# A change to a kernel

A Trainium2 kernel in raw Bass. Each change is traced through the code before it is run; then its result is given, and at the end why.

## The inputs

From the reference program:

~~~python
D_MODEL = 2048
BATCH = 1
SEQ = 512
DEPTH = 1
PLE_DIM = 256
D_CONV = D_MODEL // 2
CONV_K = 3
D_REC = D_MODEL // 2
HG_HEAD_DIM = 128
HG_HEADS = D_REC // HG_HEAD_DIM
HG_VDIM = D_REC // HG_HEADS
CHUNK = 64
EPS = 1e-6
LB_FLOOR = 1e-30
IN_SPLITS = [D_CONV, D_CONV, D_CONV, D_CONV,
             D_REC, D_REC, D_REC, D_REC,
             D_MODEL, D_MODEL]
IN_COLS = sum(IN_SPLITS)
ATTN_WIDTH = D_MODEL // 2
HEAD_DIM_ATTN = 128
N_HEADS_ATTN = ATTN_WIDTH // HEAD_DIM_ATTN
DILATION_PATTERNS = ((128, 1), (512, 4), (2048, 16))
RET_WIDTH = D_MODEL // 2
N_HEADS_RET = 4
RET_V_DIM = RET_WIDTH // N_HEADS_RET
RET_QK_DIM = RET_V_DIM // 2
RET_CHUNK = 128
MIX_WIDTH = ATTN_WIDTH + RET_WIDTH
IN_SPLIT_SIZES = (ATTN_WIDTH, ATTN_WIDTH, ATTN_WIDTH, ATTN_WIDTH,
                  N_HEADS_RET * RET_QK_DIM, N_HEADS_RET * RET_QK_DIM, RET_WIDTH, RET_WIDTH)
IN_PROJ_WIDTH = sum(IN_SPLIT_SIZES)
NORM_EPS = 1e-6
MASK_VALUE = -1e30
_drawn_inputs = setup_inputs
def setup_inputs(seed=0):
    out = dict(first_inputs(seed))
    for name, value in second_inputs(seed + 1).items():
        if name != "x":
            out[name + "_2"] = value
    return out
def setup_inputs(seed=0):
    import zlib
    import numpy as np
    out = dict(_drawn_inputs(seed))
    spreads = {}
    factors = {'norm_mix_g': 3.964,
     'hg_norm_g': 8.0,
     'ple_norm_g': 8.0,
     'final_norm_g': 2.703,
     'norm_gain_2': 8.0,
     'b_ada_2': 3.572,
     'final_gain_2': 2.844}
    for name, (base, spread) in spreads.items():
        noise = np.random.default_rng([zlib.crc32(name.encode()), seed]).standard_normal(out[name].shape)
        drawn = base * np.exp(spread * noise) if base else spread * noise
        out[name] = __import__('jax').numpy.asarray(drawn.astype(out[name].dtype))
    for name, factor in factors.items():
        out[name] = (out[name] * factor).astype(out[name].dtype)
    return out
~~~

## The kernel

This version passes the check below. Parts that the changes do not touch are left out, as marked.

~~~python
from collections import deque
import numpy as np
import concourse.bass as bass
from concourse import mybir
F32 = mybir.dt.float32
F32R = mybir.dt.float32r
F16 = mybir.dt.float16
U16 = mybir.dt.uint16
ALU = mybir.AluOpType
ACT = mybir.ActivationFunctionType
S = 512
D = 2048
# ... lines 13 to 29 left out
class Signal:
    def __init__(self, nc, name, by=1):
        self.sem, self.by, self.n, self.at = nc.alloc_semaphore(name), by, 0, {}
    def step(self, *events):
        self.n += self.by
        for e in events:
            assert e not in self.at, e
            self.at[e] = self.n
        return self.by
# ... lines 39 to 41 left out
    def wait_ge(self, signal, value):
        if self.met.get(signal, 0) < value:
            self.e.wait_ge(signal.sem, value)
            self.met[signal] = value
# ... lines 46 to 49 left out
def write_out(programs):
    asked = {name: None for name in programs}
    moved = True
    while programs and moved:
        moved = False
        for name in list(programs):
            while True:
                q = asked[name]
                if q is not None and q[1] not in q[0].at:
                    break
                moved = True
                try:
                    asked[name] = programs[name].send(None if q is None else q[0].at[q[1]])
# ... lines 63 to 79 left out
def idle(n):
    for _ in range(n):
        yield
class Turns:
    def __init__(self):
        self.chores, self.specials, self.pace, self.owed = deque(), deque(), 1.0, 0.0
# ... lines 86 to 90 left out
    def after_step(self):
        yield from self.piece(self.chores)
        self.owed += self.pace
# ... lines 94 to 102 left out
class Feed:
    def __init__(self, part):
        self.part, self.n = part, 0
    def upto(self, n):
        while self.n < n:
            self.n += 1
            yield from to_pause(self.part)
GROUPS = []
def _plan():
    cg, bg, xa, za, q, fl, iv, og = [1024 * i for i in range(8)]
    ga, gb = 8192, 10240
# ... lines 114 to 120 left out
    for name, w, nk, c in (("ga", "w_in", 16, ga), ("gb", "w_in", 16, gb), ("wa", "w_a", 8, 0), ("wb", "w_b", 8, 0)):
# ... lines 122 to 139 left out
FIRST = {}
UNITS = []
for _name, _w, _r, _nk, _c in GROUPS:
    FIRST[_name] = len(UNITS)
    for _k in range(0, _nk, 2):
        _row = _r + (_k + 8) % 16 * 128 if _name[0] == "out" else _r + _k * (64 if _name[0] in ("ga", "gb") else 128)
# ... lines 146 to 148 left out
KEPT = range(FIRST["out", 3], FIRST["out", 3] + NKEPT)
LASTU = range(FIRST["out", 3], len(UNITS))
KORDER = list(range(8, 16)) + list(range(8))
SEVEN = range(FIRST["ga", 0], FIRST["wa", 0])
# ... lines 153 to 159 stand in the diff
        return k + 1
    return min(n + AHEAD if n or k else 0, len(UNITS) - 1) + 1
def lo_upto(n, k):
    return hi_upto(n, k) if n < 2 else min(hi_upto(n, k), n + AHEAD + k % 2)
# ... lines 164 to 167 left out
def build(nc, xT, pT, vec, logits, cst, masks, ident, w_in, w_a, w_b, w_o, w_gate, w_proj,
# ... lines 169 to 171 left out
    T, A, V, G, Y = (Engine(e) for e in (nc.tensor, nc.scalar, nc.vector, nc.gpsimd, nc.sync))
    base = 16512
    def sb(name, shape, dt, at):
        return nc.alloc_sbuf_tensor_at(name, [128] + shape, dt, offset=base + at)
# ... lines 176 to 186 left out
    VV = sb("V", [NVEC], F32, C0 + 3072)
# ... lines 188 to 190 left out
    W0 = C0 + 3680 + 4 * NVEC
    KEPT_H = sb("KEPT_H", [NKEPT, 2, 512], F32R, W0 + 32768)
    KEPT_L = sb("KEPT_L", [NKEPT, 2, 512], F32R, W0 + 53248)
    GB = sb("GB", [2, 512], F32, W0 + 90112)
    GN = sb("GN", [512], F32, W0 + 94208)
    def high_of(m):
# ... lines 197 to 204 stand in the diff
    TXH = sb("TXH", [3, 8, 256], F32R, W0)
    TXL = sb("TXL", [3, 8, 256], F32R, W0 + 49152)
    OUT7 = [sb(f"OUT7_{u}", [4, 512], F32, W0 + 32768 + 8192 * u) for u in range(2)]
    def sums_of(m):
        n = m - SEVEN[0]
# ... lines 210 to 212 left out
    def split_free(m):
        if m in SEVEN:
            n = m - SEVEN[0]
            if n < 2:
                return [(xlo, ("t2", 7))]
            return [(dense, ("unit", m - 3 if n > 2 else SEVEN[0] - 1))]
        if m - SEVEN[-1] in (1, 2, 3):
            return [(dense, ("unit", SEVEN[-2])), (lo, SEVEN[-1])]
        if m in KEPT:
            return [(xlo, ("y", KORDER[-1])), (side, ("ao", 7))]
        if m in LASTU:
            return [(dense, ("unit", KEPT[0] - 1))]
        return [(dense, ("unit", m - NSPL))] * (m >= NSPL)
# ... lines 226 to 232 left out
    bank = [nc.alloc_psum_tensor(f"bank{i}", [128, 512], F32) for i in range(8)]
    dense = Signal(nc, "dense_matmuls")
# ... lines 235 to 238 left out
    xlo = Signal(nc, "operand_lo")
# ... lines 240 to 245 left out
    ld = {name: Signal(nc, f"load_{name}", 16) for name in
          ("vec", "log", "idn", "msk", "x0", "x1", "x2", "x4", "x7", "x11", "w0", "ya0", "ya1", "ya2", "ya3", "o", "sga0",
           "sga1", "sga2", "sga3", "sgb", "xt0", "xt1", "xt2", "xt3", "p", "cst",
           "ada0", "ada1", "ada2", "ada3", "ada4", "ada5", "ada6", "c0", "c1", "x3_0", "x3_1", "x3_2", "x3_3", "gate", "gain")}
# ... lines 250 to 264 left out
    def take(n, low, high):
        got = [b for b in age if shared[0] or low <= b < high][:n]
# ... lines 267 to 278 left out
    def pe_dense(name, xh, xl, ready, swap=False, kmap=None, fed=False, cols=slice(0, 512)):
        nk = NK[name]
        mine = take(4, 0, NDENSE)
        banks[name] = mine
        gone = [held[b] for b in mine]
        for i, b in enumerate(mine):
            held[b] = (free_by(name), (name, i))
        for k in range(nk):
            n = FIRST[name] + k // 2
            wh, wl = high_of(n), low_of(n)
            if fed and k == 0:
                work = [(0, i, (j,)) for j in range(3) for i in range(4)]
            elif fed and k == 1:
                work = [(1, i, (0, 1, 2)) for i in range(4)]
            else:
                work = [(k - k % 2 + j, i + k % 2 * 2, (0, 1, 2)) for i in range(2) for j in range(2)]
            for q, i, parts in work:
                kk = kmap[q] if kmap else q
                b = mine[i]
                c = slice(i * 128, i * 128 + 128)
                if swap:
                    pairs = [(xh[:, kk, c], wh[:, q % 2]), (xl[:, kk, c], wh[:, q % 2]),
                             (xh[:, kk, c], wl[:, q % 2])]
                else:
                    pairs = [(wh[:, q % 2, c], xh[:, kk]), (wh[:, q % 2, c], xl[:, kk]),
                             (wl[:, q % 2, c], xh[:, kk])]
                for j in parts:
                    l, r = pairs[j]
                    if j == 0:
                        T.wait_ge(hi, (yield hi, n if n or q else "first"))
                        T.wait_ge(xhi, (yield xhi, (ready, kk)))
                        if q == 0 and gone[i]:
                            T.wait_ge(gone[i][0], (yield gone[i]))
                    if j == 1:
                        T.wait_ge(xlo, (yield xlo, (ready, kk)))
                    if j == 2:
                        T.wait_ge(lo, (yield lo, n if n or q else "first"))
                    first, final = q == 0 and j == 0, q == nk - 1 and j == 2
                    ins = nc.tensor.matmul(bank[b][:, cols], l, r[:, cols], start=first, stop=final)
                    done = [(name, i)] * (j == 2 and q == nk - 1)
                    done += [("unit", n)] * (j == 2 and k % 2 == 1 and (q, i) == work[-1][:2])
                    if done:
                        ins.then_inc(dense.sem, dense.step(*done))
            if name[0] == "z" and k == 15:
                pe_turns.rest(2)
            yield from pe_turns.after_step()
    made = {"hi": 0, "lo": 0, "load": 0}
    def act_dense(name, feed=None, ahead=2):
        for k in range(NK[name]):
            n = FIRST[name] + k // 2
            while made["hi"] < hi_upto(n, k):
# ... lines 330 to 341 left out
                if m in SEVEN:
                    u = (m - SEVEN[0]) % 3
                    nc.scalar.copy(WH7[u][:, 0:3], raw_blocks(m)[:, 0:3]).then_inc(hi.sem, hi.step(("plain", m)))
                    A.wait_ge(dve, (yield dve, ("s4", m)))
                    nc.scalar.copy(WH7[u][:, 3:7], sums_of(m)[:, :, :]).then_inc(hi.sem, hi.step(m))
# ... lines 347 to 411 left out
    def load_unit():
# ... lines 413 to 415 left out
        if m >= NRAW:
            Y.wait_ge(lo, (yield lo, m - NRAW))
            if 0 <= m - NRAW - FIRST["qr", 0] < 8:
                Y.wait_ge(dve, (yield dve, ("bq", 2 * (m - NRAW - FIRST["qr", 0]) + 1)))
# ... lines 420 to 445 left out
    def seven_pe(name):
        mine = take(7, 0, 8)
        banks[name] = mine
        gone = [held[b] for b in mine]
        for i, b in enumerate(mine):
            held[b] = (ev_d if i else ev_a, (name, i))
        for u in range(8):
# ... lines 453 to 455 left out
            T.wait_ge(xlo, (yield xlo, ("t2", u)))
            for i, which in enumerate(PRODUCTS):
                right_high, right_low = token_block(which, u)
                made_by = ("plain", n) if SLOT[which] < 3 else n
                T.wait_ge(hi, (yield hi, made_by))
                T.wait_ge(lo, (yield lo, made_by))
                if u == 0 and gone[i]:
                    T.wait_ge(gone[i][0], (yield gone[i]))
# ... lines 464 to 479 left out
    def seven_out_dve(name):
        out = OUT7[gate_index(name) % 2]
        product = {which: bank[banks[name][i]][:, :].rearrange("p (j t) -> p j t", j=2) for i, which in enumerate(PRODUCTS)}
        at = {which: (name, i) for i, which in enumerate(PRODUCTS)}
        V.wait_ge(ev_a, (yield ev_a, at["11"]))
        V.wait_ge(dense, (yield dense, at["s2"]))
        nc.vector.tensor_tensor(quarter(out, 1, 0), product["s2"], quarter(out, 0, 0), ALU.subtract
                                ).then_inc(ev_d.sem, ev_d.step(at["s2"]))
        nc.vector.tensor_tensor(quarter(out, 0, 0), quarter(out, 0, 0), product["12"], ALU.add
                                ).then_inc(ev_d.sem, ev_d.step(at["12"]))
        V.wait_ge(dense, (yield dense, at["s1"]))
        V.wait_ge(ev_d, (yield ev_d, at["s2"]))
        nc.vector.tensor_tensor(quarter(out, 0, 1), quarter(out, 1, 0), product["s1"], ALU.add
                                ).then_inc(ev_d.sem, ev_d.step((name, "u4")))
        nc.vector.tensor_tensor(quarter(out, 1, 0), quarter(out, 1, 0), product["s3"], ALU.subtract
                                ).then_inc(ev_d.sem, ev_d.step(at["s3"]))
        V.wait_ge(ev_d, (yield ev_d, at["s3"]))
        nc.vector.tensor_tensor(quarter(out, 1, 1), quarter(out, 1, 0), product["s1"], ALU.add
                                ).then_inc(ev_d.sem, ev_d.step(at["s1"]))
        V.wait_ge(dense, (yield dense, at["s4"]))
        nc.vector.tensor_tensor(quarter(out, 0, 1), product["s4"], quarter(out, 0, 1), ALU.subtract
                                ).then_inc(ev_d.sem, ev_d.step(at["s4"]))
        V.wait_ge(dense, (yield dense, at["22"]))
        nc.vector.tensor_tensor(quarter(out, 1, 0), quarter(out, 1, 0), product["22"], ALU.subtract
                                ).then_inc(ev_d.sem, ev_d.step(at["22"]))
# ... lines 505 to 525 left out
    def token_sums_dve():
# ... lines 527 to 530 left out
        def split(k):
# ... lines 532 to 534 left out
            nc.vector.tensor_tensor(TXL[:, :, k], HF[k % 2][:, 3:6], TXH[:, :, k].bitcast(F32), ALU.subtract
                                    ).then_inc(xlo.sem, xlo.step(("t", k)))
        def split_second(k):
            V.wait_ge(xhi, (yield xhi, ("t2", k)))
            nc.vector.tensor_tensor(XL[:, k, SECOND_HALF], T2[:, k], XH[:, k, SECOND_HALF].bitcast(F32),
                                    ALU.subtract).then_inc(xlo.sem, xlo.step(("t2", k)))
        for u in range(8):
            t = HF[u % 2]
            if u > 1:
                V.wait_ge(xlo, (yield xlo, ("t", u - 2)))
# ... lines 545 to 567 left out
    def token_sums_act():
        yield from idle(7)
        A.wait_ge(dve, (yield dve, ("o", 7)))
        def split_second(k):
            A.wait_ge(dense, (yield dense, ("unit", FIRST["og", 1] + k // 2)))
# ... lines 573 to 586 left out
    def weight_sums_dve(m):
        blocks, sums = raw_blocks(m), sums_of(m)
        V.wait_ge(raw[m % NRAW], (yield raw[m % NRAW], m))
        if m - SEVEN[0] == 2:
            V.wait_ge(dense, (yield dense, ("unit", SEVEN[0] - 1)))
        elif m - SEVEN[0] in (0, 1):
            V.wait_ge(xlo, (yield xlo, ("t", 7)))
# ... lines 594 to 603 left out
    def ones_sum(out, src, event=None, start=True, stop=True):
# ... lines 605 to 649 left out
    YA = sb("YA", [8, 512], F32, W0 + 49152)
# ... lines 651 to 663 left out
    ATD = AT[:, :].rearrange("p (c x) -> p c x", x=128)
# ... lines 665 to 685 left out
    def feed_raw_dve():
        V.wait_ge(ld["vec"], (yield ld["vec"], 0))
        for k in range(16):
            V.wait_ge(xhi, (yield xhi, ("raw", k)))
            nc.vector.scalar_tensor_tensor(
                out=XL1[:, k], in0=X0[:, k], scalar=vcol("mix_g", k), in1=XH1[:, k].bitcast(F32),
                op0=ALU.mult, op1=ALU.subtract).then_inc(xlo.sem, xlo.step(("raw", k)))
# ... lines 693 to 706 left out
    def feed_h_dve():
        for k in range(17):
            if k < 16:
                V.wait_ge(dve, (yield dve, ("r0", "r")))
                V.wait_ge(xhi, (yield xhi, ("raw", k)))
                V.wait_ge(xlo, (yield xlo, ("raw", k)))
                nc.vector.tensor_tensor(X0[:, k], X0[:, k], R0[:, :], ALU.mult
                                        ).then_inc(dve.sem, dve.step(("nrm", k)))
            if k > 0:
                V.wait_ge(xhi, (yield xhi, ("h", k - 1)))
                nc.vector.scalar_tensor_tensor(
                    out=XL[:, k - 1], in0=X0[:, k - 1], scalar=vcol("mix_g", k - 1),
                    in1=XH[:, k - 1].bitcast(F32), op0=ALU.mult, op1=ALU.subtract
                    ).then_inc(xlo.sem, xlo.step(("h", k - 1)))
# ... lines 721 to 775 left out
    def forget_act(half):
        c0 = 4 * half
        yield
        if not half:
            yield from idle(5)
            A.wait_ge(xlo, (yield xlo, ("h", 7)))
# ... lines 782 to 831 left out
    def forget_dve(half):
# ... lines 833 to 835 left out
        else:
            V.wait_ge(dve, (yield dve, ("r0", "r")))
            V.wait_ge(xhi, (yield xhi, ("h", 3)))
            V.wait_ge(xlo, (yield xlo, ("h", 3)))
        for i in range(4):
            V.wait_ge(dense, (yield dense, (("fl", half), i)))
            src = bank[banks["fl", half][i]][:, :]
            if half:
                nc.vector.tensor_copy(LF[:, i], src).then_inc(ev_d.sem, ev_d.step((("fl", half), i)))
# ... lines 845 to 1021 left out
    def hgrn_dve(i, hh):
        half = hh // 4
        lf, kk, q, r = LF[:, i], KK[:, i], Q[:, i], RR[:, :]
        def take_diagonal():
# ... lines 1026 to 1032 left out
            for y in range(0, 128, 32):
                rows = slice(y, y + 32)
                msk = MASK[rows, 0, rows].unsqueeze(1).broadcast_to([32, 4, 32])
                src = b[rows, 0:192].rearrange("p (c t) -> p c t", c=4)[:, :, 0:32]
                ins = nc.vector.copy_predicated(ATD[rows, :, rows], msk, src)
            ins.then_inc(dve.sem, dve.step(("take", hh, 0)))
        def take_pairs():
# ... lines 1040 to 1042 left out
            for y in range(0, 128, 32):
                rows = slice(y, y + 32)
                msk = MASK[rows, 1, y + 1:y + 32:2].unsqueeze(1).broadcast_to([32, 4, 16])
                src = b[rows, 0:192].rearrange("p (c t) -> p c t", c=4)[:, :, 32:48]
                ins = nc.vector.copy_predicated(ATD[rows, :, y + 1:y + 32:2], msk, src)
            ins.then_inc(dve.sem, dve.step(("take", hh, 1)))
        def take_within(lev):
            h = 1 << (lev - 1)
            at = 256 if lev in (3, 5) else 0
            src = bank[banks["prod", hh, lev]][:, at:at + 256].rearrange("p (c n x) -> p c n x", c=4, x=h)
# ... lines 1053 to 1057 left out
        def take_across(lev):
# ... lines 1059 to 1062 left out
            for odd in range(2):
                for p in range(2):
                    if lev == 6:
                        y, rows, cols, at = 64 * p + 32 * odd, slice(64 * p, 64 * p + 32), 64 * p + 32, 0
                    else:
                        y, rows, cols, at = 64 * odd + 32 * p, slice(32 * p, 32 * p + 32), 64, 64
                    src = b[y:y + 32, at:at + 2 * w].rearrange("p (c t) -> p c t", c=2)
                    dst = ATD[rows, odd::2, cols:cols + w]
# ... lines 1071 to 1184 left out
    def hgrn_sp(hh):
        yield from idle(7)
        yield from turn_keys(Y, nc.sync, hh, keys_turned, BLOCKS[:8])
        yield
        yield from idle(8)
        yield from turn_head(Y, nc.sync, hh, o_turned, BLOCKS[:8])
        yield
    YH = sb("YH", [8, 512], F32R, W0)
    YL = sb("YL", [8, 512], F32R, W0 + 16384)
# ... lines 1194 to 1196 left out
    ASX = [sb(f"ASX{u}", [4, 512], F32, W0 + at) for u, at in enumerate((81920, 32768, 24576))]
# ... lines 1198 to 1200 left out
    ya_dram = nc.dram_tensor("ya_dram", [128, 8, 512], F32, kind="Internal").ap()
    o_dram = nc.dram_tensor("o_dram", [128, 8, 512], F32, kind="Internal").ap()
    gates_dram = nc.dram_tensor("gates_dram", [128, 32, 512], F32, kind="Internal").ap()
    def conv_dve(half):
        for i in range(4):
            j = 4 * half + i
            V.wait_ge(ev_d, (yield ev_d, (("xa", half), i)))
            nc.vector.tensor_scalar(YA[:, j], CGB[:, i, 0:512], vcol("conv", j), None, ALU.mult
                                    ).then_inc(dve.sem, dve.step(("conv0", j)))
            V.wait_ge(dve, (yield dve, ("conv0", j)))
            nc.vector.scalar_tensor_tensor(out=YA[:, j], in0=CGB[:, i, 1:513], scalar=vcol("conv", 8 + j),
                                           in1=YA[:, j], op0=ALU.mult, op1=ALU.add
# ... lines 1213 to 1215 left out
            nc.vector.scalar_tensor_tensor(out=YA[:, j], in0=CGB[:, i, 2:514], scalar=vcol("conv", 16 + j),
                                           in1=YA[:, j], op0=ALU.mult, op1=ALU.add
# ... lines 1218 to 1232 left out
    def silu_dve(name, dst, ready=()):
        for i in range(4):
# ... lines 1235 to 1239 left out
            if name[0] == "og":
# ... lines 1241 to 1243 left out
                nc.vector.scalar_tensor_tensor(out=dst[i], in0=dst[i], scalar=vcol("hg_g", j), in1=tmp,
                                               op0=ALU.mult, op1=ALU.mult).then_inc(dve.sem, dve.step(("silu", name, i)))
            else:
                V.wait_ge(ready[i][0], (yield ready[i]))
# ... lines 1248 to 1269 stand in the diff
    M_MADE = [(dve, ("m", j)) for j in range(16)]
    def load_c(q):
        nc.sync.dma_start(c_row(q), crow[:, 512 * q:512 * q + 512].partition_broadcast(128)
# ... lines 1273 to 1275 left out
    def ada_row(n):
        u = n % NADA
        return AST[:, u] if u < 3 else ASX[sum(n >= z for z in ADA_ZONES)][:, u - 3]
    def ada_loaded(n):
        return ld[f"ada{n % NADA}"]
    def load_ada(n):
        if n >= NADA:
            Y.wait_ge(dve, (yield dve, ("ada", n - NADA)))
        if n >= ADA_ZONES[0]:
            Y.wait_ge(xlo, (yield xlo, ("o", 7)))
        if n >= ADA_ZONES[1]:
            Y.wait_ge(dense, (yield dense, (("wa", 3), 3)))
        nc.sync.dma_start(ada_row(n), w_ada[n]).then_inc(ada_loaded(n).sem, ada_loaded(n).step(n))
    def ada_sp():
        Y.wait_ge(dense, (yield dense, ("unit", SEVEN[-1])))
        load_c(0)
        for n in range(NADA):
# ... lines 1293 to 1295 left out
        for n in range(NADA, 192):
            yield from load_ada(n)
            if n in (48 + NADA, 96 + NADA):
                load_c(n // 48 + 1)
            yield
    def c_act(q):
        A.wait_ge(ld[f"c{q % 2}"], (yield ld[f"c{q % 2}"], q))
        if q:
            A.wait_ge(dve, (yield dve, ("c", q - 1)))
        else:
            A.wait_ge(dve, (yield dve, ("silu", ("og", 1), 3)))
# ... lines 1307 to 1312 stand in the diff
            yield
    def c_dve(q):
# ... lines 1315 to 1320 stand in the diff
            V.wait_ge(ada_loaded(n), (yield ada_loaded(n), n))
            V.wait_ge(dve, (yield dve, ("c", n // 48)))
            nc.vector.tensor_tensor_reduce(ada_row(n), ada_row(n), c_row(n // 48), 1.0, 0.0, ALU.mult, ALU.add,
# ... lines 1324 to 1338 left out
    PR = sb("PR", [2, 512], F32, W0 + 40960)
    AC = sb("AC", [2, 512], F32, W0 + 45056)
    GT = sb("GT", [4, 512], F32, W0 + 81920)
# ... lines 1342 to 1350 left out
    def load_xt(i):
        Y.wait_ge(xlo, (yield xlo, ("m", 4 * i + 3)))
# ... lines 1353 to 1361 left out
    def feed_g_dve():
        for k in range(17):
            if k < 16:
# ... lines 1365 to 1367 left out
                else:
                    V.wait_ge(xhi, (yield xhi, ("g", k - 4)))
                    V.wait_ge(xlo, (yield xlo, ("g", k - 4)))
                nc.vector.tensor_tensor(GT[:, k % 4], X1[:, k], NN[:, 1], ALU.mult
                                        ).then_inc(dve.sem, dve.step(("gn", k)))
            if k > 0:
                V.wait_ge(xhi, (yield xhi, ("g", k - 1)))
                nc.vector.scalar_tensor_tensor(
                    out=XL[:, k - 1], in0=GT[:, (k - 1) % 4], scalar=vcol("ple_g", k - 1),
                    in1=XH[:, k - 1].bitcast(F32), op0=ALU.mult, op1=ALU.subtract
                    ).then_inc(xlo.sem, xlo.step(("g", k - 1)))
                yield
    def feed_xg_act():
        A.wait_ge(dve, (yield dve, "gf"))
        for k in range(16):
            A.wait_ge(dve, (yield dve, ("x2", k)))
            A.wait_ge(dense, (yield dense, ("unit", FIRST["gate", 3] + k // 2)))
# ... lines 1385 to 1387 left out
    def feed_xg_dve():
        V.wait_ge(dve, (yield dve, "gf"))
        for k in range(16):
            V.wait_ge(xhi, (yield xhi, ("xg", k)))
            nc.vector.scalar_tensor_tensor(
                out=XL[:, k], in0=X1[:, k], scalar=GF[:, k:k + 1], in1=XH[:, k].bitcast(F32),
                op0=ALU.mult, op1=ALU.subtract).then_inc(xlo.sem, xlo.step(("xg", k)))
            yield
    def feed_h2_act():
        A.wait_ge(dve, (yield dve, "mod"))
        for k in range(16):
            A.wait_ge(dve, (yield dve, ("h2n", k)))
            A.wait_ge(dense, (yield dense, ("unit", FIRST["qr", 0] + k // 2)))
# ... lines 1401 to 1403 left out
    def feed_h2_dve():
        for k in range(17):
            if k < 16:
# ... lines 1407 to 1411 left out
                else:
                    V.wait_ge(xhi, (yield xhi, ("h2", k - 4)))
                    V.wait_ge(xlo, (yield xlo, ("h2", k - 4)))
# ... lines 1415 to 1417 left out
            if k > 0:
                V.wait_ge(xhi, (yield xhi, ("h2", k - 1)))
                nc.vector.scalar_tensor_tensor(
                    out=XL[:, k - 1], in0=GT[:, (k - 1) % 4], scalar=MOD[:, k - 1:k],
                    in1=XH[:, k - 1].bitcast(F32), op0=ALU.add, op1=ALU.subtract
                    ).then_inc(xlo.sem, xlo.step(("h2", k - 1)))
# ... lines 1424 to 1427 left out
    def rows_of(feed, n):
        for i in range(1, n + 1):
            yield from feed.upto(i)
            yield
# ... lines 1432 to 1439 left out
    def spill_sp():
        for k in range(16):
            if k % 4 == 3:
                Y.wait_ge(dve, (yield dve, ("x3", k)))
                nc.sync.dma_start(x3_dram[:, k - 3:k + 1], X1[:, k - 3:k + 1]
                                  ).then_inc(spilled.sem, spilled.step(k))
            if k == 15:
                Y.wait_ge(dve, (yield dve, "mod"))
# ... lines 1448 to 1451 left out
    YY = sb("Y", [16, 512], F32, W0 + 32768)
# ... lines 1453 to 1516 left out
    def three(b, high, low, right_high, right_low, start=True, stop=True):
        nc.tensor.matmul(b, high, right_high, start=start, stop=False)
        nc.tensor.matmul(b, high, right_low, start=False, stop=False)
# ... lines 1520 to 1825 left out
    def attention_sp(h):
        for u in range(2):
            yield from idle(3 if u else 5)
            Y.wait_ge(dve, (yield dve, ("atr", h, 2 * u)))
            Y.wait_ge(dve, (yield dve, ("atr", h, 2 * u + 1)))
            Y.wait_ge(side, (yield side, ("ao", h - 1) if h else ("rv", 3, 1)))
# ... lines 1832 to 1860 left out
    def feed_y_act():
        for k in KORDER:
            A.wait_ge(dve, (yield dve, ("gated", k)))
            A.wait_ge(dense, (yield dense, ("unit", FIRST["z", 4] + k // 2)))
            nc.scalar.copy(XH[:, k], YY[:, k]).then_inc(xhi.sem, xhi.step(("y", k)))
            yield
    def feed_y_dve():
        for k in KORDER:
            V.wait_ge(xhi, (yield xhi, ("y", k)))
            nc.vector.tensor_tensor(XL[:, k], YY[:, k], XH[:, k].bitcast(F32), ALU.subtract
                                    ).then_inc(xlo.sem, xlo.step(("y", k)))
            yield
    y_feed = {"act": Feed(feed_y_act()), "dve": Feed(feed_y_dve())}
    def pe():
        shared[0] = True
        turns = pe_turns
# ... lines 1877 to 1880 left out
        yield from pe_dense(("fl", 0), XH1, XL1, "raw", fed=True)
        yield from turns.finish(turns.specials)
        for half in range(2):
            if half:
                yield from pe_dense(("fl", 1), XH, XL, "h")
                yield from turns.finish(turns.specials)
            yield from pe_dense(("q", half), XH, XL, "h", fed=not half)
            shared[0] = False
            yield from pe_dense(("iv", half), XH, XL, "h", swap=True)
            for i in range(4):
                turns.specials.append(hgrn_pe(i, 4 * half + i))
            for name in ("cg", "xa", "bg", "za"):
                yield from pe_dense((name, half), XH, XL, "h")
        yield from pe_dense(("og", 0), XH, XL, "h")
        yield from pe_dense(("og", 1), XH, XL, "h")
        yield from turns.finish(turns.specials)
        shared[0] = True
        for name in ("ga", "gb"):
# ... lines 1899 to 1905 stand in the diff
            yield from pe_dense(("wo", g), XH, XL, "m", fed=g == 0)
        for g in range(4):
            yield from pe_dense(("proj", g), PH, PL, "p")
# ... lines 1909 to 1914 left out
        for g in range(4):
            yield from pe_dense(("gate", g), XH, XL, "g", fed=True)
        turns.specials.append(second_norm_pe())
        yield from pe_dense(("qr", 0), XH, XL, "xg")
        yield from turns.finish(turns.specials)
        yield from pe_dense(("kr", 0), XH, XL, "h2")
        shared[0] = False
        for half in range(2):
            yield from pe_dense(("vr", half), XH, XL, "h2", swap=True)
# ... lines 1924 to 1927 left out
        for half in range(2):
            yield from pe_dense(("qa", half), XH, XL, "h2")
            while half and left:
                yield from turns.piece(turns.specials)
            yield from pe_dense(("ka", half), XH, XL, "h2")
            yield from pe_dense(("va", half), XH, XL, "h2", swap=True)
# ... lines 1934 to 1936 left out
        for zb in ZBASE:
            yield from pe_dense(("z", zb), XH, XL, "h2")
# ... lines 1939 to 1946 left out
        for g in range(3):
            yield from pe_dense(("out", g), XH, XL, "y", kmap=KORDER, fed=True)
        yield from pe_dense(("out", 3), XH, XL, "y", kmap=KORDER, fed=True, cols=EARLY)
# ... lines 1950 to 1953 left out
    def second_norm_pe():
# ... lines 1955 to 1957 left out
        for n, key in enumerate(keys):
            age.remove(banks[key])
            age.insert(n, banks[key])
        for n, key in enumerate(keys[:2]):
# ... lines 1962 to 1976 left out
    def late_dense_pe():
        b, was = special_bank("late", dve, ("o1", 3))
        T.wait_ge(was[0], (yield was))
        for q in range(16):
            kk, m = KORDER[q], FIRST["out", 3] + q // 2
# ... lines 1982 to 2012 left out
    def act_program():
        turns = act_turns
# ... lines 2015 to 2019 left out
        for half in range(2):
# ... lines 2021 to 2025 left out
            turns.chores.append(work)
            yield from act_dense(("q", half), None if half else h_feed["act"])
            yield from turns.finish(turns.chores)
            for i in range(4):
# ... lines 2030 to 2032 left out
                else:
                    A.wait_ge(xlo, (yield xlo, ("h", 15)))
# ... lines 2035 to 2053 left out
            yield from silu_act(("za", half), SILU_BEFORE)
        turns.chores.append(token_sums_act())
        yield from act_dense(("og", 0))
        yield from silu_act(("og", 0), SILU_BEFORE)
# ... lines 2058 to 2074 stand in the diff
            yield from act_dense(("wa", g), None if g else ya_feed, 4)
        m_feed = Feed(split_act("m", XH, M, M_MADE, O_GONE))
# ... lines 2077 to 2085 stand in the diff
                A.wait_ge(dve, (yield dve, ("ada", ADA_ZONES[1] - 1)))
                A.wait_ge(xlo, (yield xlo, ("o", 7)))
                A.wait_ge(dense, (yield dense, (("wb", 3), 3)))
                for k in range(2):
                    nc.scalar.copy(PH[:, k], PR[:, k]).then_inc(xhi.sem, xhi.step(("p", k)))
            for i in range(4):
                j = 4 * g + i
                A.wait_ge(ev_d, (yield ev_d, (("wo", g), i)))
                if j == 0:
                    dst = AC[:, 0]
                    A.wait_ge(xlo, (yield xlo, ("o", 7)))
                else:
                    dst = GT[:, i]
# ... lines 2099 to 2102 left out
                nc.scalar.activation(dst, X1[:, j], ACT.Square).then_inc(act.sem, act.step(("sq1", j)))
        yield from turns.finish(turns.specials)
        turns.pace = 1.0
        for g in range(4):
# ... lines 2107 to 2113 left out
            if g == 0:
                yield from rsqrt_act("r_ple", NN[:, 0], NN[:, 1])
                turns.specials.append(rows_of(g_feed["act"], 16))
        for g in range(4):
            if g == 3:
                turns.specials.append(idle(2))
                turns.specials.append(rows_of(xg_feed["act"], 12))
            yield from act_dense(("gate", g), g_feed["act"])
            for i in range(4):
# ... lines 2123 to 2125 left out
                else:
                    A.wait_ge(xlo, (yield xlo, ("g", 12 + i)))
# ... lines 2128 to 2130 left out
            if g < 3:
                turns.chores.append(squares_act(g))
                continue
            yield from turns.finish(turns.chores)
# ... lines 2135 to 2174 left out
        for half in range(2):
# ... lines 2176 to 2183 left out
            for name, dst in (("ka", K), ("va", Vt)):
# ... lines 2185 to 2240 left out
    def squares_act(g):
        for j in range(4 * g, 4 * g + 4):
            A.wait_ge(dve, (yield dve, ("x2", j)))
            for u in range(2):
                scale = vcol("fin_g", j) if u else 1.0
                if j == 0:
                    A.wait_ge(side, (yield side, ("r_ple", "sum")))
                    dst = AC[:, u]
                else:
# ... lines 2250 to 2252 left out
                    dst = SQ2[:, u]
# ... lines 2254 to 2341 left out
    def last_stores_sp():
        for k, n in ((0, 1), (1, 1), (2, 2), (4, 2), (6, 2), (8, 2), (10, 2), (12, 2), (14, 1), (15, 1)):
            Y.wait_ge(dve, (yield dve, ("out", 13 if k == 12 else k)))
            nc.sync.dma_start(ov[:, k:k + n], XO[:, k:k + n]).then_inc(stored.sem, stored.step(("early", k)))
        Y.wait_ge(act, (yield act, ("o1", "first")))
        nc.sync.dma_start(ot[:, 0:256], OT[:, 0:256]).then_inc(stored.sem, stored.step(("late", 0)))
        Y.wait_ge(dve, (yield dve, ("o1", 3)))
        nc.sync.dma_start(ot[:, 1536:2048], OT[:, 1536:2048]).then_inc(stored.sem, stored.step(("late", 3)))
        Y.wait_ge(act, (yield act, ("o1", 1)))
        Y.wait_ge(dve, (yield dve, ("o1", 2)))
        nc.sync.dma_start(ot[:, 256:1536], OT[:, 256:1536]).then_inc(stored.sem, stored.step(("late", 1)))
    def second_norm_act():
# ... lines 2354 to 2363 left out
        yield from rows_of(h2_feed["act"], 6)
    def second_norm_dve():
# ... lines 2366 to 2392 left out
        yield from rows_of(h2_feed["dve"], 6)
# ... lines 2394 to 2397 left out
    def dve_program():
        turns = dve_turns
# ... lines 2400 to 2406 left out
        for half in range(2):
# ... lines 2408 to 2412 left out
            turns.chores.append(work)
            yield from dve_dense(("q", half), None if half else h_feed["dve"])
            yield from turns.finish(turns.chores)
# ... lines 2416 to 2431 left out
            turns.chores.append(conv_dve(half))
            yield from dve_dense(("bg", half))
            yield from turns.finish(turns.chores)
            for i in range(4):
# ... lines 2436 to 2438 left out
                nc.vector.tensor_tensor(YA[:, j], YA[:, j], bank[banks["bg", half][i]][:, :], ALU.mult
                                        ).then_inc(ev_d.sem, ev_d.step((("bg", half), i)))
            yield from dve_dense(("za", half))
            yield from silu_dve(("za", half), [YA[:, 4 * half + i] for i in range(4)],
                                [(ev_d, (("bg", half), i)) for i in range(4)])
        turns.chores.append(token_sums_dve())
        yield from dve_dense(("og", 0))
        yield from silu_dve(("og", 0), [O[:, i] for i in range(4)])
# ... lines 2447 to 2462 stand in the diff
            yield from dve_dense(("wa", g), None if g else ya_feed, 4)
            for i in range(4):
                V.wait_ge(dense, (yield dense, (("wa", g), i)))
                V.wait_ge(ld[f"sga{g}"], (yield ld[f"sga{g}"], 0))
                nc.vector.tensor_tensor(M[:, 4 * g + i], M[:, 4 * g + i], bank[banks["wa", g][i]][:, :], ALU.mult
                                        ).then_inc(ev_d.sem, ev_d.step((("wa", g), i)))
        m_feed = Feed(split_dve("m", XL, M, XH, 16))
# ... lines 2470 to 2475 stand in the diff
                V.wait_ge(dense, (yield dense, (("wb", g), i)))
                V.wait_ge(ld["sgb"], (yield ld["sgb"], g))
                nc.vector.tensor_tensor(SG[:, i], SG[:, i], bank[banks["wb", g][i]][:, :], ALU.mult
                                        ).then_inc(ev_d.sem, ev_d.step((("wb", g), i)))
                V.wait_ge(ev_d, (yield ev_d, (("wb", g), i)))
                V.wait_ge(ev_d, (yield ev_d, (("wa", g), i)))
# ... lines 2482 to 2487 stand in the diff
            if g == 0:
                for k in range(2):
                    V.wait_ge(xhi, (yield xhi, ("p", k)))
                    V.wait_ge(dve, (yield dve, ("ada", ADA_ZONES[1] - 1)))
                    nc.vector.tensor_tensor(PL[:, k], PR[:, k], PH[:, k].bitcast(F32), ALU.subtract
                                            ).then_inc(xlo.sem, xlo.step(("p", k)))
# ... lines 2494 to 2502 left out
        turns.pace = 1.0
        yield from modulation_dve()
        for g in range(4):
            yield from dve_dense(("proj", g))
            if g == 0:
                yield from rsqrt_dve("r_ple", 1.0 / D, NN[:, 0], NN[:, 1], NN[:, 2])
                turns.specials.append(rows_of(g_feed["dve"], 16))
# ... lines 2510 to 2515 left out
        for g in range(4):
            if g == 3:
                turns.specials.append(idle(2))
                turns.specials.append(rows_of(xg_feed["dve"], 12))
# ... lines 2520 to 2522 left out
            for i in range(4):
# ... lines 2524 to 2529 left out
                V.wait_ge(xlo, (yield xlo, ("g", j)))
# ... lines 2531 to 2561 left out
        for zb in ZBASE:
            if zb == 4:
                turns.chores.append(idle(5))
                turns.chores.append(rows_of(y_feed["dve"], 7))
# ... lines 2566 to 2568 left out
            if zb == 4:
                yield from turns.finish(turns.specials)
                turns.chores.clear()
# ... lines 2572 to 2577 left out
            turns.chores.append(z_rest_dve(zb))
            if zb == 4:
                yield from turns.finish(turns.chores)
# ... lines 2581 to 2596 left out
    def pool_program():
# ... lines 2598 to 2625 left out
        G.wait_ge(xlo, (yield xlo, ("h2", 15)))
# ... lines 2627 to 2643 left out
    def sp():
        turns = sp_turns
# ... lines 2646 to 2670 left out
        def spill_ya():
            yield from idle(4)
            Y.wait_ge(dve, (yield dve, ("silu", ("za", 1), 3)))
            nc.sync.dma_start(ya_dram, YA[:, :, :]).then_inc(ya_spilled.sem, ya_spilled.step(0))
            yield
        def spill_heads():
            yield from idle(2)
            Y.wait_ge(dve, (yield dve, ("silu", ("og", 1), 3)))
            nc.sync.dma_start(o_dram, O[:, :, :]).then_inc(o_spilled.sem, o_spilled.step(0))
            yield
        turns.chores.append(spill_ya())
        yield from sp_dense(("og", 0))
        yield from sp_dense(("og", 1))
        yield from turns.finish(turns.specials)
        def reload_ya():
# ... lines 2686 to 2705 stand in the diff
            Y.wait_ge(dve, (yield dve, ("ada", ADA_ZONES[0] - 1)))
            load_gate(ld["sgb"], 0, SG[:, :, :], 4)
            yield
        def next_gate(g):
            yield
            Y.wait_ge(ev_d, (yield ev_d, (("wb", g - 1), 3)))
            load_gate(ld["sgb"], g, SG[:, :, :], 4 + g)
            yield
        turns.chores.append(spill_heads())
        for name in ("ga", "gb"):
            for g in range(4):
                if name == "gb" and g == 3:
                    turns.chores.append(reload_ya())
# ... lines 2719 to 2730 stand in the diff
        yield from load_xt(0)
        yield from load_xt(1)
        def load_rest():
            yield from idle(5)
            yield from load_xt(2)
# ... lines 2736 to 2746 stand in the diff
        turns.pace = 1.0
        for name in ("proj", "gate"):
            for g in range(4):
                yield from sp_dense((name, g))
# ... lines 2751 to 2764 left out
        Y.wait_ge(side, (yield side, ("ao", 7)))
        Y.wait_ge(spilled, (yield spilled, 15))
# ... lines 2767 to 2769 left out
        Y.wait_ge(gate_row, (yield gate_row, 0))
# ... lines 2771 to 2778 left out
        Y.wait_ge(stored, stored.n)
        Y.wait_ge(spilled, spilled.n)
# ... lines 2781 to 2793 left out
def kernel(**inputs):
# ... lines 2795 to 2804 left out
    arrays = {
        "xT": np.ascontiguousarray(i["x"][0].T), "pT": np.ascontiguousarray(i["p"][0, 0].T),
# ... lines 2807 to 2821 left out
~~~

## The check

Each version is built for the chip and then run in the instruction-level simulator with its race detector on. The run must end, and the outputs must be finite and agree with the reference within bounds. A version can fail by a data race, a semaphore race, a deadlock, NaN or inf, wrong values, a read of memory that it has not written, or a refusal by the build. The simulator fills memory that was never written with NaN and refuses most reads of bytes that still belong to an earlier tile.

## Change 1, to the kernel above

~~~diff
--- before.py
+++ after.py
@@ -153,7 +153,8 @@
 PRODUCTS = ("11", "12", "s2", "s3", "s1", "s4", "22")
 SLOT = {"11": 0, "12": 1, "22": 2, "s3": 3, "s1": 4, "s2": 5, "s4": 6}
 FIRST_HALF, SECOND_HALF = slice(0, 256), slice(256, 512)
-NADA, ADA_PACE = 7, 1.6
+NADA = 7
+YPLACE = [j // 2 + 4 * (j % 2) for j in range(8)]
 ADA_ZONES = (28, 98)
 def hi_upto(n, k):
     if n < 2:
@@ -197,8 +198,8 @@
         return KEPT_H[:, m - KEPT[0]] if m in KEPT else WH[:, m % NSPL]
     def low_of(m):
         return KEPT_L[:, m - KEPT[0]] if m in KEPT else WL[:, m % NSPL]
-    WH7 = [sb(f"WH7_{u}", [7, 256], F32R, at) for u, at in enumerate((W0 + 24576, W0 + 80896, 16384))]
-    WL7 = [sb(f"WL7_{u}", [7, 256], F32R, at) for u, at in enumerate((W0 + 73728, W0 + 92160, 23552))]
+    WH7 = [sb(f"WH7_{u}", [7, 256], F32R, at) for u, at in enumerate((W0 + 80896, W0 + 24576, 16384))]
+    WL7 = [sb(f"WL7_{u}", [7, 256], F32R, at) for u, at in enumerate((W0 + 92160, W0 + 73728, 23552))]
     SUMS = [sb(f"SUMS{u}", [4, 256], F32, at) for u, at in enumerate((W0 + 88064, 30720))]
     HF = [sb(f"HF{u}", [6, 256], F32, at) for u, at in enumerate((W0 + 81920, W0 + 24576))]
     T2 = sb("T2", [8, 256], F32, W0 + 73728)
@@ -1248,22 +1249,23 @@
                 nc.vector.tensor_tensor(dst[i], dst[i], tmp, ALU.mult
                                         ).then_inc(dve.sem, dve.step(("silu", name, i)))
     SILU_BEFORE = {("za", 1): ("za", 0), ("og", 0): ("za", 1), ("og", 1): ("og", 0)}
-    def split_act(tag, dst, src, made_by, gone=None):
-        for k in range(len(made_by)):
+    def split_act(tag, dst, src, made_by, gone=None, place=None):
+        for k in place or range(len(made_by)):
             A.wait_ge(made_by[k][0], (yield made_by[k]))
             if gone:
                 A.wait_ge(gone[k][0], (yield gone[k]))
             nc.scalar.copy(dst[:, k], src[:, k]).then_inc(xhi.sem, xhi.step((tag, k)))
             yield
-    def split_dve(tag, dst, src, high, n):
-        for k in range(n):
+    def split_dve(tag, dst, src, high, n, gone=None, place=None):
+        for k in place or range(n):
             V.wait_ge(xhi, (yield xhi, (tag, k)))
-            if tag == "ya" and k > 3:
-                V.wait_ge(dense, (yield dense, ("unit", SEVEN[-1])))
+            if gone:
+                V.wait_ge(gone[k][0], (yield gone[k]))
             nc.vector.tensor_tensor(dst[:, k], src[:, k], high[:, k].bitcast(F32), ALU.subtract
                                     ).then_inc(xlo.sem, xlo.step((tag, k)))
             yield
     YA_MADE = [(ld[f"ya{j % 4}"], 0) for j in range(8)]
+    YL_GONE = [(dense, ("unit", FIRST["gb", 3] + 2 * (j % 4) + 1 if j < 4 else SEVEN[-3])) for j in range(8)]
     O_MADE = [(ld["o"], 0)] * 8
     GATES_GONE = [(dense, ("unit", SEVEN[-1]))] * 8
     O_GONE = [(dense, ("unit", FIRST["wb", 3] + j // 2)) for j in range(8)] + GATES_GONE
@@ -1307,6 +1309,7 @@
         A.use(SIG)
         nc.scalar.activation(SGT[:, :], c_row(q), ACT.Sigmoid).then_inc(act.sem, act.step(("c", q)))
     def ada_act():
+        yield from idle(3)
         for n in range(192):
             if n in (0, 4, 70, 118):
                 yield from c_act((n + 46) // 48)
@@ -1315,6 +1318,7 @@
         V.wait_ge(act, (yield act, ("c", q)))
         nc.vector.tensor_tensor(c_row(q), c_row(q), SGT[:, :], ALU.mult).then_inc(dve.sem, dve.step(("c", q)))
     def ada_dve():
+        yield from idle(6)
         for n in range(192):
             if n in (0, 20, 80, 130):
                 yield from c_dve((n + 40) // 48)
@@ -1899,7 +1903,7 @@
             for g in range(4):
                 yield from seven_pe((name, g))
         for g in range(4):
-            yield from pe_dense(("wa", g), YH, YL, "ya", fed=g == 0)
+            yield from pe_dense(("wa", g), YH, YL, "ya", kmap=YPLACE, fed=g == 0)
         for g in range(4):
             yield from pe_dense(("wb", g), XH, XL, "o")
         for g in range(4):
@@ -2058,17 +2062,17 @@
         yield from act_dense(("og", 1))
         yield from turns.finish(turns.specials)
         yield from silu_act(("og", 1), SILU_BEFORE)
-        ya_feed = Feed(split_act("ya", YH, YA, YA_MADE))
+        ya_feed = Feed(split_act("ya", YH, YA, YA_MADE, place=YPLACE))
         for name in ("ga", "gb"):
             for g in range(4):
                 if name == "gb" and g == 3:
-                    turns.chores.append(idle(7))
-                    turns.chores.append(rows_of(ya_feed, 2))
+                    turns.chores.append(idle(9))
+                    turns.chores.append(rows_of(ya_feed, 4))
                 yield from act_dense((name, g))
                 yield from seven_out_act((name, g))
                 turns.specials.append(seven_gate_act((name, g)))
         turns.specials.append(ada_act())
-        turns.pace = ADA_PACE
+        turns.pace = 1.4
         for g in range(4):
             if g == 1:
                 turns.chores.append(rows_of(Feed(split_act("o", XH, O, O_MADE, GATES_GONE)), 8))
@@ -2077,9 +2081,11 @@
         for g in range(4):
             if g == 3:
                 turns.chores.append(rows_of(m_feed, 16))
+            turns.pace = 0.8 if g == 3 else 1.6
             yield from act_dense(("wb", g))
         yield from m_feed.upto(8)
         for g in range(4):
+            turns.pace = 1.8 if g else 1.2
             yield from act_dense(("wo", g), None if g else m_feed)
             if g == 0:
                 A.wait_ge(ld["p"], (yield ld["p"], 0))
@@ -2447,16 +2453,16 @@
         yield from dve_dense(("og", 1))
         yield from turns.finish(turns.specials)
         yield from silu_dve(("og", 1), [O[:, 4 + i] for i in range(4)])
-        ya_feed = Feed(split_dve("ya", YL, YA, YH, 8))
+        ya_feed = Feed(split_dve("ya", YL, YA, YH, 8, YL_GONE, YPLACE))
         for name in ("ga", "gb"):
             for g in range(4):
                 if name == "gb" and g == 3:
-                    turns.chores.append(idle(7))
-                    turns.chores.append(rows_of(ya_feed, 2))
+                    turns.chores.append(idle(9))
+                    turns.chores.append(rows_of(ya_feed, 4))
                 yield from dve_dense((name, g))
                 yield from seven_out_dve((name, g))
         turns.specials.append(ada_dve())
-        turns.pace = ADA_PACE
+        turns.pace = 1.4
         for g in range(4):
             if g == 1:
                 turns.chores.append(rows_of(Feed(split_dve("o", XL, O, XH, 8)), 8))
@@ -2470,6 +2476,7 @@
         for g in range(4):
             if g == 3:
                 turns.chores.append(rows_of(m_feed, 16))
+            turns.pace = 0.8 if g == 3 else 1.6
             yield from dve_dense(("wb", g))
             for i in range(4):
                 j = 4 * g + i
@@ -2482,6 +2489,7 @@
                 nc.vector.tensor_tensor(M[:, j], M[:, j], SG[:, i], ALU.add).then_inc(dve.sem, dve.step(("m", j)))
         yield from m_feed.upto(8)
         for g in range(4):
+            turns.pace = 1.8 if g else 1.2
             yield from dve_dense(("wo", g), None if g else m_feed)
             if g == 3:
                 yield from turns.finish(turns.specials)
@@ -2686,20 +2694,20 @@
             for k in range(4):
                 yield from idle(3)
                 Y.wait_ge(dense, (yield dense, ("unit", FIRST["gb", 3] + 2 * k + 1)))
-                nc.sync.dma_start(YA[:, k:k + 5:4], ya_dram[:, k:k + 5:4]).then_inc(ld[f"ya{k}"].sem, ld[f"ya{k}"].step(0))
+                nc.sync.dma_start(YA[:, k:k + 5:4], ya_dram[:, 2 * k:2 * k + 2]).then_inc(ld[f"ya{k}"].sem, ld[f"ya{k}"].step(0))
                 yield
         def load_gate(signal, event, dst, n):
             nc.sync.dma_start(dst, gates_dram[:, 4 * n:4 * n + 4]).then_inc(signal.sem, signal.step(event))
         def reload_rest():
             yield
-            Y.wait_ge(xlo, (yield xlo, ("ya", 3)))
+            Y.wait_ge(xlo, (yield xlo, ("ya", YPLACE[3])))
             load_gate(ld["sga0"], 0, M[:, 0:4], 0)
             yield
             for n in (6, 7):
                 Y.wait_ge(gates_spilled[n % 2], (yield gates_spilled[n % 2], n))
             nc.sync.dma_start(O[:, :, :], o_dram).then_inc(ld["o"].sem, ld["o"].step(0))
             yield from idle(4)
-            Y.wait_ge(xlo, (yield xlo, ("ya", 7)))
+            Y.wait_ge(xlo, (yield xlo, ("ya", YPLACE[7])))
             for g in range(1, 4):
                 load_gate(ld[f"sga{g}"], 0, M[:, 4 * g:4 * g + 4], g)
                 yield from idle(4)
@@ -2719,12 +2727,17 @@
                     turns.chores.append(reload_rest())
                 yield from sp_dense((name, g))
         turns.specials.append(ada_sp())
-        turns.pace = ADA_PACE
+        turns.pace = 1.4
         for g in range(4):
             yield from sp_dense(("wa", g))
         for g in range(4):
             if g:
                 turns.chores.append(next_gate(g))
+            if g == 1:
+                Y.wait_ge(xlo, (yield xlo, ("o", 7)))
+                nc.sync.dma_start(PR[:, :, :], pT.rearrange("(k p) s -> p k s", p=128)
+                                  ).then_inc(ld["p"].sem, ld["p"].step(0))
+            turns.pace = 0.8 if g == 3 else 1.6
             yield from sp_dense(("wb", g))
         yield from turns.finish(turns.chores)
         Y.wait_ge(dense, (yield dense, (("wb", 3), 3)))
@@ -2736,11 +2749,10 @@
             yield from idle(4)
             yield from load_xt(3)
         turns.chores.append(load_rest())
+        turns.pace = 1.2
         yield from sp_dense(("wo", 0))
         yield from turns.finish(turns.chores)
-        Y.wait_ge(xlo, (yield xlo, ("o", 7)))
-        nc.sync.dma_start(PR[:, :, :], pT.rearrange("(k p) s -> p k s", p=128)
-                          ).then_inc(ld["p"].sem, ld["p"].step(0))
+        turns.pace = 1.8
         for g in range(1, 4):
             yield from sp_dense(("wo", g))
         yield from turns.finish(turns.specials)
~~~

### Trace

1. Hunks in order.
- `ADA_PACE` is removed. `YPLACE` = [0,4,1,5,2,6,3,7] is added.
- `WH7`/`WL7` slots 0 and 1 swap addresses. Slot 0 becomes W0+80896 / W0+92160, slot 1 becomes W0+24576 / W0+73728.
- `split_act` and `split_dve` walk `place`. `split_dve` waits on `gone[k]`, with the new list `YL_GONE`.
- `ada_act` and `ada_dve` gain leading idles.
- `pe_dense("wa")` gets `kmap=YPLACE`.
- ACT and DVE feed 4 ya rows (was 2) during ("gb",3), and the paces change.
- `reload_ya` reads `ya_dram[:, 2k:2k+2]`.
- The `reload_rest` waits become ("ya",5) and ("ya",7).
- The load of `PR` (W0+40960) moves from after ("wo",0) to before ("wb",1) on SP.

2. Values under the permutation. DMA k writes rows k and k+4 of `YA` from dram rows 2k and 2k+1. So `YA[0]`=row 0, `YA[4]`=row 1, `YA[1]`=row 2, and `YA[7]`=row 7. In `pe_dense`, `kk = kmap[q]` while the weight is `wh[:, q % 2]` of unit k//2. For q=1, kk=4, which is row 1. For q=2, kk=1, which is row 2. For q=7, kk=7, which is row 7. The pairing is right. `YA_MADE[j]` is `ya{j % 4}`, the DMA that writes slots j%4 and j%4+4. Shapes are [128,2,512] on both sides.

3. Slot of each SEVEN unit. With nk=16 each group has 8 units, so there are 64 in all and n=0..63, with `u = n % 3`. ("gb",3) is n=56..63. n=63 and 60 use slot 0, n=61 and 58 use slot 1, n=62 and 59 use slot 2. A slot holds 7·256·4 = 7168 bytes. The new slot 1 has `WH7` at 24576..31744 and `WL7` at 73728..80896. Its last user is n=61 = `SEVEN[-3]`.

4. Is `YL` written while PE still reads what lies under it? Row k of `YL` sits at 16384+2048k.
- Rows 0..3 cover 16384..24576, which is `TXH[:, 2]`, with rows 2k and 2k+1 of that block under `YL` row k. `YL_GONE[j<4]` waits on unit FIRST["gb",3]+2j+1, the last reader of token row 2j+1, and the skill page TensorE: Matmul & The Clock Gate states that matmuls complete in program order.
- Rows 4..7 cover 24576..32768, and the new `WH7[1]` lies inside that range. They wait on `SEVEN[-3]`, its last reader from step 3.

The list is indexed by row k, as the loop uses it. Both halves close on `V.wait_ge(gone[k][0], ...)`.

5. `YH` rows 0, 4, 1, 5 are now written early by ACT over `TXH[:, 0]` and `TXH[:, 1]`. Row 4 sits at 8192..10240, which is block 1, token rows 0 and 1. Its wait on `ya0` follows SP's wait on unit +1. Row 5 waits on `ya1`, behind unit +3. The transitive chain covers both.

6. Can the earlier feed deadlock? DVE row 4 needs unit 61 finished on PE. It is the second feed item, after `idle(9)`. The first 9 steps are k=0..8, row 0 comes after k=9 (n=60), and row 4 comes after k=10, or one step later if chore changes consume a step. At k=9, `hi_upto` is n+AHEAD+1 and `lo_upto` is min(hi_upto, n+AHEAD+1), so unit 61 is made for any AHEAD ≥ 1. On SP, `reload_ya` waits on units +1 and +3 at unchanged positions, and ACT waits on `ya1` at about k=11 or 12, after its units through 61 are written. AHEAD and `piece` are left out. The printed lines show no cycle.

7. First use of the swapped slots.
- n=0 now writes `WH7[0]` at 80896..88064, over `HF[0]` (81920..88064). `split_free` for n<2 waits on `(xlo, ("t2", 7))`, and that applies to both n=0 and n=1, so the swap keeps the same guard.
- n=1 covers `HF[1]` and rows 0 to 6 of `T2` under that same wait.
- `WL7[0]` at 92160..99328 is written one unit earlier than before, also behind ("t2",7).
- Whether ("t2",7) follows ("t",7) in `token_sums_dve` is in lines left out. The choice among slots 0 and 1 is symmetric in the printed code.

8. End of SEVEN. `split_free` for units SEVEN[-1]+1..3 waits on unit `SEVEN[-2]` (n=62, slot 2 at 16384/23552) and on `lo` of n=63. Slot 2 and n=62 are unchanged. n=63 now lives at W0+80896 and W0+92160. `ASX[0]` at 81920 is loaded by `ada_sp` behind `Y.wait_ge(dense, ("unit", SEVEN[-1]))`, which covers the last read of slot 0.

9. `reload_rest` waits.
- `M[:, 0:4]` formerly waited on ("ya",3) and now waits on ("ya",5), the fourth item in order (rows 0,4,1,5 done). The address of `M` is left out. If it aliased `YA` rows 0..3, rows 2 and 3 would still be unread. If it aliases the raw staging, or storage freed after four feed steps, the wait matches.
- SP runs this chore after `reload_ya`, whose last wait is on unit +7 = `SEVEN[-1]`, so PE reads of SEVEN data are done.
- The second wait is ("ya",7) as before, still the last item.
- The first item cannot be decided from the printed lines.

10. The moved `PR` load covers 40960..45056. Who else uses those bytes?
- `OUT7[1]` covers 40960..49152. It holds the gates of ("gb",3) until they are spilled. SP waits on `gates_spilled` for n=6 and 7 in `reload_rest` before it loads `O`, and ("o",7) on `xlo` follows `ld["o"]`. The wait `Y.wait_ge(xlo, ("o", 7))` moves with the DMA, so that use is covered.
- `ASX[1]` covers 32768..40960 and ends exactly at `PR`. `ASX[2]` covers 24576..32768. `AC` starts at 45056. None of them overlap.
- If `O` lies under `PR`, ("o",7) closes it too.
- `SG` and `c_row` addresses are left out.
- The ("o",7) event comes from the DVE chore started at ("wa",1), and the ("wb",0) matmuls already need it, so SP blocking before ("wb",1) adds no cycle.
- Readers still wait on `ld["p"]`, which has a single DMA.

11. Paces and idles move ada pieces relative to the dense steps. Each read waits on `ada_loaded(n)`, and each reload waits on ("ada", n−7). The zone waits ("o",7) at n≥28 and (("wa",3),3) at n≥98 are kept. With SP at pace 1.4 over four groups of 8 steps, about 45 pieces are issued by the end of wa. n=28 falls around step 17, inside ("wa",2), after the o feed at ("wa",1). n=98 falls in wb. ACT waits on ("ada",97) after ("wo",0), by which point DVE has done roughly 45+38+6+19−6 ≈ 102 pieces plus c pieces. DVE's own wait on ("ada",97) sits after ("wo",0), and `finish` comes only at g==3. That self-wait needs at least 98 rows emitted: 32·1.4 + 24·1.6 + 8·0.8 + 16·1.2 = 108.8, less 6 idle steps leaves about 102. That is enough.

12. Weighing. No printed line shows a fault. The permutation matches, and the ada count clears 98. The riskiest new access is DVE's write of `YL` rows 4..7 over `WH7[1]`, which `YL_GONE` closes with the wait on `SEVEN[-3]`. The open items are the place of `M` under the ("ya",5) wait and what lies under the earlier `PR` load. Either would show as a data race. The forecast is a pass.

Verdict before the run: it passes the check (chance of passing: 66 in 100).

### Result

The version failed with a data race.

~~~text
RaceCondition: Single-core race (core 0)
WRITE(M_110) without proper synchronization with prior op READ(YA_91) which is Activation instruction #619, but this WRITE is only synchronized with Activation instructions through #615. The current op is SDMA packets on HWDGE queue of SP (qSPDynamicHW) engines 0,1,2,3,4,5,6,7,8,9,10,11,12,13,14,15 (#413 on engine 0).
Prior Instruction I-12458 : ACT TensorCopy wait:S[load_ya3]>=16 out=[dt.float32r@YH_108_set+1536:[[4096, 128], [1, 512]]] in=[dt.float32@YA_91_set+1536:[[4096, 128], [1, 512]]]  update:S[operand_hi]++1
Current Instruction I-12358 :  SP DMACopy wait:S[operand_lo]>=52 out=[dt.float32@M_110_set:[[8192, 128], [1, 2048]]] in=[dt.float32@gates_dram_set:[[16384, 128], [1, 2048]]] queue=qSPDynamicHW mode=Copy oob_is_err=True cce_op=AluOpType.bypass single_packet=False ant_dge_precooked=True  update:S[load_sga0]+=16
~~~

## Trying a fix

Step 9's open branch is the fault: `load_sga0` writes `M[:, 0:4]` while Activation #619 reads `YA` row 3 (+1536). The changed wait, `operand_lo>=52`, is ("ya", 5), synchronized only through #615. The repair must wait for row 3, seventh in `YPLACE`; it follows every read of rows 0–3.

~~~diff
--- before.py
+++ after.py
@@ -2701,5 +2701,5 @@
         def reload_rest():
             yield
-            Y.wait_ge(xlo, (yield xlo, ("ya", YPLACE[3])))
+            Y.wait_ge(xlo, (yield xlo, ("ya", 3)))
             load_gate(ld["sga0"], 0, M[:, 0:4], 0)
             yield
~~~

DVE's split of row 3 follows ACT's copy of it, and both engines walk rows 0, 4, 1, 5, 2, 6, 3, so the new wait covers all reads of rows 0 to 3. SP now blocks until the seventh feed item, probably early in ("wa", 0); weight loads are likely far enough ahead to avoid a deadlock. Left-out buffers under the swapped slots or the earlier `PR` load could still hide a second race. A pass is more likely than not. Chance of passing: 77 in 100.

The patched version passed the check.

The pass confirms that waiting for ("ya", 3) orders the overwrite behind the last reads of rows 0 to 3; the patched version was not run on a chip. The patch cures the fault. The wait moves from the fourth feed item to the seventh for `load_sga0` and for the load of `O` behind it in `reload_rest`; the loads into `M` rows 4 to 15 already waited for `("ya", 7)`, the eighth. The rest of the change stays. The pass also removes the forecast's doubts about a deadlock and a second race, which rested on left-out lines.

## Why change 1 failed

The deciding rule is the one that the race message applies: an overwrite must be ordered after every read of the old bytes, whatever order the readers take. Before the change rows were split in order 0..7, so `("ya", 3)` closed rows 0 to 3 at the fourth step.

A chip is exposed too (not run). The Trainium skill, "Trainium Architecture — The Big Picture", says engines synchronize only through semaphores, so gate values could be split as ya rows.

The trace in hindsight. Step 9 reached the line, but offered "storage freed after four feed steps" as an equal alternative without testing it, and step 12 concluded "No printed line shows a fault."

The address of `M` is left out, but the printed waits pointed one way. The old pair guarded `M[:, 0:4]` with `("ya", 3)` and the later rows of `M` with `("ya", 7)`, which fits `M` rows 0 to 3 lying over `YA` rows 0 to 3, and the rest of `YA` under later rows of `M`. Step 9 itself noted that `reload_ya` already waits on unit `SEVEN[-1]`, so the `xlo` wait was not there for SEVEN readers.

Step 12 should have ranked this above the `YL` write, which step 4 had closed. Its other open item, the earlier `PR` load, stands unchanged in the patched version, which passes. Step 11's "n=98 falls in wb" does not follow from its own paces: 32·1.4 + 24·1.6 + 8·0.8 = 89.6 pieces by the end of wb, which puts n=98 in ("wo", 0). This slip has no bearing on the race.

To carry over. When a feed loop's row order is permuted, list for every wait on one of its events the rows finished before and after the change. A wait that guards an overwrite must come after the reads of all rows whose bytes are overwritten: the last of those rows in the new order, or a later event, is enough, while the event at the same position need not be.
